# A change to a kernel

A Trainium2 kernel in raw Bass. Each change is traced through the code before it is run; then its result is given, and at the end why.

## The inputs

From the reference program:

~~~python
D_MODEL = 1024
BATCH = 1
SEQ = 256
DEPTH = 1
GRID_W = 64
CTX_LEN = 256
HEAD_DIM = 64
RWKV_WIDTH = D_MODEL
RWKV_HEADS = RWKV_WIDTH // HEAD_DIM
DECAY_LORA = 64
ICLR_LORA = 64
GATE_LORA = 128
GN_EPS = 64e-5
NORM_EPS = 1e-12
CONV_WIDTH = D_MODEL
CONV_GROUPS = CONV_WIDTH // HEAD_DIM
CONV_K = 3
N_EXPERTS = 32
TOP_K = 4
D_FF = D_MODEL
SWIGLU_LIMIT = 7.0
SWIGLU_ALPHA = 1.702
MOE_BLOCK = 256
RMS_EPS = 1e-6
K_OFF = 0
V_OFF = K_OFF + RWKV_WIDTH
DECAY_OFF = V_OFF + RWKV_WIDTH
ICLR_OFF = DECAY_OFF + 2 * DECAY_LORA
STATE_COLS = ICLR_OFF + 2 * ICLR_LORA
R_OFF = STATE_COLS
GLORA_OFF = R_OFF + RWKV_WIDTH
SHIFT_COLS = GLORA_OFF + GATE_LORA
CONV_OFF = SHIFT_COLS
GATE_OFF = CONV_OFF + 3 * CONV_WIDTH
N_IN = GATE_OFF + 2 * D_MODEL
kernel_name = 'hybrid_rwkv7_shortconv_moe_diffusion_block'
~~~

The reference program's inputs, by name, type and shape:

~~~text
x: float32 [1, 256, 1024]
c: float32 [1, 1024]
ctx: float32 [1, 256, 1024]
c_ctx: float32 [1024]
w_ada: float32 [1, 1024, 6144]
b_ada: float32 [1, 6144]
norm_pre_mix: float32 [1, 1024]
norm_post_mix: float32 [1, 1024]
norm_pre_ffn: float32 [1, 1024]
norm_post_ffn: float32 [1, 1024]
w_in: float32 [1, 1024, 8576]
mu_shift: float32 [1, 3456]
w0: float32 [1, 2, 1024]
w_decay_up: float32 [1, 2, 64, 1024]
a0: float32 [1, 2, 1024]
w_iclr_up: float32 [1, 2, 64, 1024]
k_k: float32 [1, 1024]
k_a: float32 [1, 1024]
r_k: float32 [1, 16, 64]
w_gate_up: float32 [1, 128, 1024]
ln_x_w: float32 [1, 1024]
ln_x_b: float32 [1, 1024]
conv_w: float32 [1, 3, 1024]
w_out: float32 [1, 1024, 1024]
w_router: float32 [1, 1024, 32]
b_router: float32 [1, 32]
w_exp_in: float32 [1, 32, 1024, 2048]
b_exp_in: float32 [1, 32, 2048]
w_exp_out: float32 [1, 32, 1024, 1024]
b_exp_out: float32 [1, 32, 1024]
~~~

## The kernel

This version passes the check below. Parts that the changes do not touch are left out, as marked.

~~~python
import itertools
from contextlib import ExitStack, contextmanager
import numpy as np
import concourse.bass as bass
from concourse import mybir
F32 = mybir.dt.float32
F32R = mybir.dt.float32r
I32 = mybir.dt.int32
ALU = mybir.AluOpType
ACT = mybir.ActivationFunctionType
AX = mybir.AxisListType.X
P = 128
D = 1024
KT = D // P
NTOK = 256
T = 2 * NTOK
TT = NTOK // P
GRID_W = 64
C = 64
NC = T // C
NL = NC // 2
NE = 32
HALF = 64
# ... lines 24 to 46 left out
for _name, _w in (("ident", P), ("ones", P), ("heads", P), ("headmean", P), ("before", P), ("slots", P),
                  ("cls", 4), ("who", NE), ("halves", P), ("ebefore", P), ("enum", 1), ("scan0", T), ("scan1", T),
# ... lines 49 to 52 left out
def constants():
# ... lines 54 to 59 left out
    put("ones", 1.0)
# ... lines 61 to 63 left out
    put("before", (p[:, None] < p[None]).astype(np.float32))
    put("slots", np.broadcast_to(p % HALF, (P, P)))
    put("who", (p[:, None] % NE == np.arange(NE)).astype(np.float32))
    put("halves", (p[:, None] // NE % 2 == p[None] // HALF).astype(np.float32))
    put("ebefore", (p[:, None] < np.arange(P)[None] % NE).astype(np.float32))
    put("enum", p[:, None] % NE)
    put("eye", (p[:, None] % C == np.arange(C)[None]).astype(np.float32))
    put("cls", (p[:, None] % 4 == np.arange(4)).astype(np.float32))
    t = np.arange(T)
    put("scan0", (t % C != 0).astype(np.float32)[None])
    put("scan1", (t % C != C - 1).astype(np.float32)[None])
    s, u = (p % C)[:, None], np.arange(C)[None]
    block = s // BLK == u // BLK
    for d in (0, 1):
        later = u > s if d == 0 else u < s
        earlier = u < s if d == 0 else u > s
        put(f"nF{d}", -(later & block).astype(np.float32))
        put(f"eF{d}", (later & ~block).astype(np.float32))
        put(f"nP{d}", -(earlier & block).astype(np.float32))
        put(f"sF{d}", later.astype(np.float32))
        put(f"iF{d}", (later | (u == s)).astype(np.float32))
    return out
class Region:
    def __init__(self, tensor, start, end, more=None):
        self.tensor, self.at, self.end, self.more = tensor, start, end, more
    def take(self, *shape):
        n = int(np.prod(shape))
        if self.at + n > self.end and self.more is not None:
            return self.more.take(*shape)
        v = self.tensor[:, self.at:self.at + n]
        self.at += n
        assert self.at <= self.end, (self.at, self.end)
        if len(shape) == 2:
            v = v.rearrange("p (a b) -> p a b", b=shape[1])
        if len(shape) == 3:
            v = v.rearrange("p (a b c) -> p a b c", b=shape[1], c=shape[2])
        return v
@contextmanager
def phase_semaphores(nc):
    given = []
    def sem(name):
        given.append(nc.alloc_semaphore(name))
        return given[-1]
    yield sem
    nc.clear_and_free_semaphores(given)
    nc.all_engine_barrier()
class Steps:
    def __init__(self, eng, own):
        self.eng, self.own, self.count = eng, own, {}
    def __call__(self, ins, sem=None):
        sem = self.own if sem is None else sem
        self.count[sem.name] = self.count.get(sem.name, 0) + 1
        ins.then_inc(sem, 1)
        self.eng.wait_ge(sem, self.count[sem.name])
SLOTS = 12
RAW = 12
MIXED = 3
ARENA = 41 * 1024 + 768 - RAW * 2048
# ... lines 122 to 132 stand in the diff
        lu_loaded = ctx.enter_context(nc.semaphore("lu_loaded"))
        k = lambda n: cst[:, CONST[n][0]:CONST[n][0] + CONST[n][1]]
        table = sb("table", [P, NJOB + 2, 5])
        jobs, count = sb("jobs", [1, NJOB + 2], I32), sb("count", [1, 1], I32)
# ... lines 137 to 151 stand in the diff
            r = Region(arena, 0, ARENA)
            first = dict(arena=arena, zw=r.take(NSLOT, KT, P), hT=r.take(KT, T), free=r.at)
            mixing(**shared, **first)
            project(**shared, **first)
        experts(**shared)
def mixing_weights(nc, step, k, out, mu):
    for q in range(4):
        nc.vector.tensor_scalar(out(f"q{q}"), mu, k("cls")[:, q:q + 1], None, ALU.mult)
    step(nc.vector.tensor_scalar(out("om"), mu, -1.0, 1.0, ALU.mult, ALU.add))
    nc.vector.tensor_tensor(out("prev"), out("q0"), out("q2"), ALU.add)
    step(nc.vector.tensor_tensor(out("next"), out("q1"), out("q3"), ALU.add))
def qshift(nc, step, z, out, col, done, ctx_tokens=True):
    t0 = NTOK if ctx_tokens else 0
    add = lambda o, i, m, s=None: step(nc.vector.scalar_tensor_tensor(
        out=o, in0=i, scalar=col(m), in1=o, op0=ALU.mult, op1=ALU.add), s)
    if ctx_tokens:
        add(out[:, 1:NTOK], z[:, 0:NTOK - 1], "prev")
        yield
        add(out[:, 0:NTOK - 1], z[:, 1:NTOK], "next")
        yield
    rows = lambda v: v[:, t0:t0 + NTOK].rearrange("p (r w) -> p r w", w=GRID_W)
    o, i = rows(out), rows(z)
    add(o[:, :, 1:GRID_W], i[:, :, 0:GRID_W - 1], "q0")
    yield
    add(o[:, :, 0:GRID_W - 1], i[:, :, 1:GRID_W], "q1")
    yield
    add(out[:, t0 + GRID_W:t0 + NTOK], z[:, t0:t0 + NTOK - GRID_W], "q2")
    yield
    add(out[:, t0:t0 + NTOK - GRID_W], z[:, t0 + GRID_W:t0 + NTOK], "q3", done)
    yield
def mixing(nc, a, k, par, xl, MT, modT, npost, raw, arena, PS, zw, hT, free, cst, zw_loaded, lu_loaded, colv, rowv, **_):
    with ExitStack() as ctx:
        sem = ctx.enter_context(phase_semaphores(nc))
        r = Region(arena, free, ARENA, Region(raw.rearrange("p q n -> p (q n)"), 0, RAW * 2048))
        lu = r.take(3, P)
        mu_sh = r.take(3)
        mx = {m: r.take(3) for m in MIX}
        twT, laT, sgT = r.take(T), r.take(T), r.take(NTOK)
        k_sh, r_sh = r.take(T), r.take(NTOK)
        v_two = [r.take(T) for b in (0, 1)]
        KK, KD = r.take(T), [r.take(T) for d in (0, 1)]
        PC_two = [r.take(2 * NC) for b in (0, 1)]
        cT, tmp, scale = (r.take(KT, 2) for _ in range(3))
        bada, stat, root = r.take(48), r.take(4, 3), r.take(1)
        cu, ct = (r.take(NTOK) for _ in range(2))
        r = r.more
        RH_two = [[r.take(NL, C) for d in (0, 1)] for b in (0, 1)]
        GAT, ZB, ZX = r.take(T), r.take(T), r.take(T)
        gy_two, cv_two = ([r.take(NTOK) for b in (0, 1)] for _ in range(2))
        ys, yc, yq, bo = (r.take(NTOK) for _ in range(4))
        rows = r.take(2, 512)
        early = Region(r.tensor, r.at, r.end)
        TW, CUM = ([r.take(T) for d in (0, 1)] for _ in range(2))
        TEE = r.take(6 * T)
        TA, E1, E2 = ([TEE[:, (i + d) * T:(i + d + 1) * T] for d in (0, 1)] for i in (0, 2, 4))
        AL2, BE2 = ([r.take(NC, 2 * C).rearrange("p c (i t) -> p c i t", i=2) for d in (0, 1)] for _ in range(2))
        AL, BE = ([v[d][:, :, 0, :] for d in (0, 1)] for v in (AL2, BE2))
# ... lines 209 to 254 left out
        S = {n: sem("m_" + n) for n in names}
        order = [list(range(NC)), list(range(NL - 1, -1, -1)) + list(range(NC - 1, NL - 1, -1))]
        H = [slice(C * h, C * h + C) for h in (0, 1)]
        bank = {"c": (0, 1), "a": (3, 5), "b": (4, 6), "m": (3, 4), "n": (5, 6)}
# ... lines 259 to 273 left out
        both = lambda c0, c1: slice(c0, NC + c1 + 1, NC + c1 - c0)
        state = lambda w: PS[:, STATE_BANK[w], 0:2 * C].rearrange("p (d t) -> p d t", t=C)
        block = ctx.enter_context(nc.Block())
        def tile_of(i):
            return xc[:, i, :] if i < TT else xl[:, i - TT, :]
# ... lines 279 to 320 left out
        def _(pool):
# ... lines 322 to 327 left out
            for j in range(KT):
# ... lines 329 to 362 left out
                if j == KT - 1:
                    mod = lambda i: modT[:, i * KT:(i + 1) * KT, 0]
                    step(tt(colv[:, 0, :], mod(2), npost[:, 0, :], ALU.mult))
                    step(ts(colv[:, 1, :], mod(4), 1.0, 1.0, ALU.mult, ALU.add))
                    step(tt(colv[:, 1, :], colv[:, 1, :], npost[:, 1, :], ALU.mult))
                    step(ts(colv[:, 2, :], mod(3), 1.0, 0.0, ALU.mult, ALU.add))
                    step(tt(colv[:, 3, :], mod(5), npost[:, 2, :], ALU.mult))
                    pool.wait_ge(S["z_mm"], NSLOT * KT)
                    for m in range(4):
# ... lines 372 to 374 left out
                        step(tt(gdiag[m % 2], k("ident").unsqueeze(1).broadcast_to([P, 4, P]),
                                colv[:, m // 2 * 3, kt:kt + 4].unsqueeze(2).broadcast_to([P, 4, P]), ALU.mult), S["gdiag_dn"])
# ... lines 377 to 380 left out
        def _(act):
# ... lines 382 to 440 left out
            for kt in range(KT):
                v = hT[:, kt, 0:NTOK]
                step(A(v, v, ACT.Identity, scale=scale[:, kt, 1:2], bias=modT[:, kt, 1:2]), ctx_dn)
# ... lines 444 to 456 left out
            for j in range(KT):
                def halves(job, out, d, b):
                    act.wait_ge(S[f"{job}_mm"], (1 if job == "vt" else 2) * j + d + 1)
                    src = PS[:, b, :].rearrange("p (q n) -> p q n", n=P)
                    to = out.rearrange("p (q e) c -> p q e c", e=2)
                    for h in (0, 1):
                        for e in (0, 1):
                            ins = A(to[H[h], :, e, :], src[H[e], :, H[h]], ACT.Copy)
# ... lines 465 to 534 left out
                step(A(root, k("ones")[:, 0:1], ACT.Sqrt))
# ... lines 536 to 541 left out
        def _(pe):
# ... lines 543 to 571 left out
            def loras(j):
# ... lines 573 to 576 left out
                for i, src in enumerate((twT, laT)):
                    for d in (0, 1):
                        mm(PS[:, LORA_BANK[2 * i + d], :], lu[H[d], i, :], src[H[d], :], start=True, stop=True).then_inc(S["lora_mm"], 1)
# ... lines 580 to 649 left out
            for j in range(KT):
                def run(start, end, m=None):
                    for n in range(start, end):
                        ahead(j + 1, n)
                    if j == KT - 1 and m is not None and m < 4:
# ... lines 655 to 657 left out
                        mm(PS[:, K_BANK, :], k("ones"), gdiag[m % 2].rearrange("p q n -> p (q n)"),
# ... lines 659 to 662 left out
                def product(out, lhsT, rhs, c, at, to, start=True, stop=True):
                    for h in (0, 1):
                        ins = mm(out[H[h ^ to], c, :], lhsT[H[h ^ at], c, :], rhs[H[h ^ at], c, :], start=start, stop=stop)
                    return ins
                def add(out, src, c, at, to, place=None):
                    for h in (0, 1):
                        ins = mm(out[H[h ^ to], c if place is None else place, :], k("ident")[H[h ^ at], H[h ^ at]],
                                 src[H[h ^ at], c, :], start=False, stop=True, skip_group_check=place is not None)
# ... lines 671 to 676 left out
                def readout(c, d, out):
                    if c < NL:
                        return product(out, BE[d][:, NL:NC, :], RH[d], c, 0, 0)
                    for h in (0, 1):
                        ins = mm(out[H[h], c, :], KA[d][H[h], c, :], RH[d][H[h], c - NL, :], start=True, stop=True)
                    return ins
                def flip(job, b, src):
                    for c in range(NC):
                        for d in (0, 1):
                            for h in (0, 1):
                                ins = mm(bk(b, d)[H[h ^ d], c, :], src[d][H[h], c, :], k("ident")[H[h], H[h]], start=True, stop=True)
                    ins.then_inc(S[f"{job}_mm"], 1)
                def wide(banks, lhsT, rhs, c, at, to):
                    out = PS[:, banks[2 * c // NC], c % (NC // 2) * 2 * C:(c % (NC // 2) + 1) * 2 * C].rearrange("p (i t) -> p i t", i=2)
                    for h in (0, 1):
                        ins = mm(out[H[h ^ to]], lhsT[H[h ^ at], c, :], rhs[H[h ^ at]], start=True, stop=True)
# ... lines 693 to 707 left out
                def flat(c):
                    for h in (0, 1):
                        ins = mm(bk("c", 0)[H[h], c, :], BE[0][H[h], c, :], k("ident")[H[h], H[h]], start=True, stop=True)
# ... lines 711 to 826 left out
                            fill(j + 1, m)
                    else:
                        for m in range(28 * n // of, 28 * (n + 1) // of):
                            out_rows(m)
                if j < KT - 1:
                    receptance(j + 1)
                    loras(j + 1)
                if j == KT - 1:
                    pe.wait_ge(S["grow_ev"], 4)
                GAPS = 2 * NC - 2
                gap = 0
                for d in (0, 1):
                    waits(d, "WT_ev", "U0_ev")
                pe.wait_ge(S["Y64_ev"], 2 * j + 1)
                if j < KT - 1:
                    pe.wait_ge(S["ssq_dn"], j + 2)
                for i in range(NC):
                    if i > 0:
                        pe.wait_ge(S["s_dn"], (NC - 1) * j + i)
                        for d in (0, 1):
                            c = order[d][i]
                            for h in (0, 1):
                                ins = mm(state(0)[H[h], d, :], WT[d][H[h], c, :], SS[H[h], d, i - 1, :], start=True, stop=True)
                        ins.then_inc(S["u_mm"], 1)
                        between(gap, GAPS)
                        gap += 1
                    if i == NC - 1:
                        break
                    for d in (0, 1):
                        c = order[d][i]
                        for h in (0, 1):
                            out = state(1)[H[h], d, :]
                            mm(out, KTK[d][H[h], c, :], VT[H[h], c, :], start=d == 0, stop=False, skip_group_check=True)
                    if i > 0:
                        pe.wait_ge(S["un_dn"], (NC - 1) * j + i)
                    for d in (0, 1):
                        c = order[d][i]
                        for h in (0, 1):
                            un = UN if i > 0 else U0
                            ins = mm(state(1)[H[h], d, :], BT[d][H[h], c, :], un[d][H[h], c, :], start=False, stop=True, skip_group_check=True)
                    ins.then_inc(S["s_mm"], 1)
                    between(gap, GAPS)
                    gap += 1
                if j < KT - 1:
                    pe.wait_ge(S["v_dn"], j + 2)
                pe.wait_ge(S["read_dn"], j + 1)
                pe.wait_ge(S["un_dn"], (NC - 1) * (j + 1))
                for c in range(NL):
                    out = PS[:, EPI, c * C:(c + 1) * C]
                    for d in (0, 1):
                        i = order[d].index(NL + c)
                        for h in (0, 1):
                            mm(out[H[h]], SS[H[h], d, i - 1, :], RH[d][H[h], c, :], start=d == 0, stop=False)
                        for h in (0, 1):
                            mm(out[H[h]], UN[d][H[h], NL + c, :], RB[d][H[h], c, :], start=False, stop=False)
                    for h in (0, 1):
                        ins = mm(out[H[h]], VT[H[h], NL + c, :], RK[0][H[h], c, :], start=False, stop=True)
                ins.then_inc(S["y_mm"], 1)
# ... lines 885 to 892 stand in the diff
            prelude = Steps(dve, seq0)
            step = Steps(dve, S["dve_seq"])
            pp = lambda n: par[:, PAR[n], :]
            def modulation(g):
                dve.wait_ge(cols_mm, g + 1)
                src = PS[:, COLS_BANK[min(g, 1)], :].rearrange("p (m n s) -> p n m s", n=4, s=32)[:, :, :, 0:2]
                to = modT[:, g * 16:(g + 1) * 16, :].rearrange("p (n m) s -> p n m s", n=4)
                bias = bada[:, g * 16:(g + 1) * 16].rearrange("p (n m) -> p n m", n=4).unsqueeze(3).broadcast_to([P, 4, 4, 2])
                step(tt(to, src, bias, ALU.add), cols_ev)
            def shared_shift(i, o):
                n = NTOK if i == 2 else T
                dve.wait_ge(shared_om, i + 1)
                for _ in qshift(nc, step, PS[:, SHARED_BANK[i], 0:n], o, lambda m: mx[m][:, i:i + 1], shared_dn, i < 2):
                    pass
            dve.wait_ge(small_in, 64)
            dve.wait_ge(consts_in, 16)
            step(nc.vector.memset(csil, 0.0))
            dve.wait_ge(sig_ready, 1)
            step(tt(csil[:, :, 0:2], tmp, cT, ALU.mult), silu_ready)
            for i in range(4):
                dve.wait_ge(ss_ready, i + 1)
                step(ts(stat[:, i, 1:2], stat[:, i, 0:1], 1.0 / D, EPS, ALU.mult, ALU.add), ms_ready)
            for i in range(4):
                dve.wait_ge(rms_ready, i + 1)
                step(nc.vector.reciprocal(stat[:, i, 1:2], stat[:, i, 2:3]))
                if i >= 2:
                    dve.wait_ge(xt_mm, 2 * (i - 1))
                step(ts(xn[:, i % 2, :], tile_of(i), stat[:, i, 1:2], None, ALU.mult), xn_ready)
                for half in range(2):
                    dve.wait_ge(xt_mm, 2 * i + half + 1)
                    src = PS[:, 3 + half, :].rearrange("p (q t) -> p q t", t=P)
                    step(nc.vector.tensor_copy(hT[:, 4 * half:4 * half + 4, i * P:(i + 1) * P], src), xt_ev)
            for n in ("w0_0", "w0_1", "a0_0", "a0_1"):
                ts(pp("h" + n), pp(n), 0.5, None, ALU.mult)
            ts(pp("hka"), pp("k_a"), 0.5, None, ALU.mult)
            ts(pp("omka"), pp("k_a"), -0.5, 1.0, ALU.mult, ALU.add)
            step(ts(pp("hrk"), pp("r_k"), 0.5, None, ALU.mult))
            for t in "kvr":
                mixing_weights(nc, step, k, lambda n: pp(f"{n}_{t}"), pp(f"mu_{t}"))
            modulation(0)
            step(stt(out=scale, in0=modT[:, KT:2 * KT, :], scalar=1.0, in1=pp("npm").unsqueeze(2).broadcast_to([P, KT, 2]),
                     op0=ALU.add, op1=ALU.mult), scale_dn)
            for kt in range(KT):
                v = hT[:, kt, NTOK:T]
                step(ts(v, v, scale[:, kt, 0:1], modT[:, kt, 0:1], ALU.mult, ALU.add), lat_dn)
            dve.wait_ge(mu_in, 16)
            for q in range(4):
                ts(mx[f"q{q}"], mu_sh, k("cls")[:, q:q + 1], None, ALU.mult)
            prelude(ts(mx["om"], mu_sh, -1.0, 1.0, ALU.mult, ALU.add))
            tt(mx["prev"], mx["q0"], mx["q2"], ALU.add)
            prelude(tt(mx["next"], mx["q1"], mx["q3"], ALU.add))
            def keys(j):
                dve.wait_ge(S["omk_ev"], j + 1)
                yield from qshift(nc, step, PS[:, K_BANK, :], k_sh, lambda m: c_(j, m + "_k"), S["k_dn"])
            def norms(j):
                dve.wait_ge(S["ssq_mm"], j + 1)
                step(ts(KK, PS[:, K_BANK, :], 1e-24, None, ALU.max), S["ssq_dn"])
# ... lines 950 to 1101 left out
                        step(tt(SS[:, :, i, :], state(1), PC[:, w].unsqueeze(2).broadcast_to([P, 2, C]), ALU.mult), S["s_dn"])
                    else:
                        for d in (0, 1):
                            at = d * NC + order[d][i]
                            step(stt(out=SS[:, d, i, :], in0=state(1)[:, d, :], scalar=PC[:, at:at + 1], in1=kept[:, d, :],
                                     op0=ALU.mult, op1=ALU.add), S["s_dn"] if d else None)
                    between(2 if i < 4 else 3)
                for _ in others:
                    pass
            centre(KT - 1)
            spread(KT - 1)
            merge(KT - 1)
NOSLOT = 1024.0
ROWS = (0, 1, 2, 7)
def project(nc, a, k, par, xl, MT, modT, npost, raw, raw_in, arena, PS, zw, cst, zw_loaded, table, jobs, count, bin_,
            bin_loaded, rowv, colv, gT, take, hgT, r2, bsel, **_):
    with ExitStack() as ctx:
        sem = ctx.enter_context(phase_semaphores(nc))
        r = Region(arena, NSLOT * KT * P, ARENA)
        wo = zw.rearrange("p s k c -> p (s k c)").rearrange("p (q n) -> p q n", n=D)
        rows = [r.take(D) for _ in range(3)]
        sq = r.take(D)
        st = r.take(2, 8)
        xT = [r.take(KT, P) for i in range(TT)]
        wr1, wr2, part = r.take(KT, NE), r.take(KT, NE), r.take(TT, D)
        wr = r.take(KT, NE)
        br = r.take(NE)
        lg, ex, sel, eq, cn, pos, gg = (r.take(TT, NE) for _ in range(7))
        sel2 = sq[:, 0:TT * P].rearrange("p (i n) -> p i n", n=P)
        more, rank, inside, base = r.take(1), r.take(EXTRA), r.take(EXTRA), r.take(EXTRA)
        pT = r.take(TT, P)
        first = r.take(1)
        m8 = r.take(TT, 8)
        H = [slice(HALF * h, HALF * h + HALF) for h in (0, 1)]
        GU, HG = 4, 6
        names = ["take0_dn", "bsel0_dn", "ga0_mm", "hg0_ev", "b0_mm", "in_small", "wr_dn", "base_mm", "base_dn", "mix_mm", "part_dn", "ss_ev", "ms_dn", "sd_ev", "x1_dn", "ss2_ev", "ms2_dn",
                 "sd2_ev", "r2_dn", "xt_mm", "xt_ev", "xt1_ev", "lg_mm", "negm_dn", "ex_ev", "sel_dn", "pos_mm", "g_dn",
                 "gt_mm", "gt_ev", "dve_seq", "act_seq", "pool_seq", "more_dn", "start_mm", "pos_dn", "pt_mm", "pt_ev",
                 "inside_dn", "extra_mm"]
        XT = ((0, 1), (2, 7))
        S = {n: sem("c_" + n) for n in names}
        block = ctx.enter_context(nc.Block())
        @block.sync
        def _(sp):
            sp.dma_start(wr, a["w_router"].rearrange("(q p) n -> p q n", p=P)).then_inc(S["in_small"], 16)
            sp.dma_start(br, a["b_router"].partition_broadcast(P)).then_inc(S["in_small"], 16)
            sp.dma_start(bin_, a["b_exp_in"]).then_inc(bin_loaded, 16)
            for s in range(SLOTS):
                sp.dma_start(raw[:, s, :], a["w_exp"][s]).then_inc(raw_in[s], 16)
        @block.gpsimd
        def _(pool):
            tt = nc.gpsimd.tensor_tensor
            step = Steps(pool, S["pool_seq"])
            wide = lambda n: colv[:, n, :].unsqueeze(2).broadcast_to([P, KT, NE])
            pool.wait_ge(S["in_small"], 32)
            step(tt(wr2, wr, wide(2), ALU.mult), S["wr_dn"])
            step(tt(wr1, wr, wide(1), ALU.mult), S["wr_dn"])
        @block.tensor
        def _(pe):
            mm = nc.tensor.matmul
            def gather_some(kts):
                for kt in kts:
                    for i in range(TT):
                        for h in range(2):
                            ins = mm(PS[H[h], HG, kt * HALF:(kt + 1) * HALF], xl[:, i, kt * P + HALF * h:kt * P + HALF * (h + 1)],
                                     take[:, i, :], start=i == 0, stop=i == TT - 1)
                return ins
            pe.wait_ge(zw_loaded[KT - 1], 16 * (KT + 1))
            for i in range(TT):
                for n in range(2):
                    ins = mm(PS[:, MIXED + 2 * i + n, :], MT[:, KT - 1, i * P:(i + 1) * P], wo[:, KT - 1, n * 512:(n + 1) * 512],
                             start=False, stop=True, skip_group_check=True)
# ... lines 1174 to 1187 stand in the diff
                        ins.then_inc(S["xt_mm"], 1)
            for i in range(TT):
                pe.wait_ge(S["xt1_ev"] if i else S["xt_ev"], 2)
                for kt in range(KT):
                    ins = mm(PS[:, 3 * (1 - i), 0:NE], xT[i][:, kt, :], wr1[:, kt, :], start=kt == 0, stop=kt == KT - 1)
                ins.then_inc(S["lg_mm"], 1)
            pe.wait_ge(bin_loaded, 16)
            pe.wait_ge(S["bsel0_dn"], 1)
            for g in range(2):
# ... lines 1197 to 1204 stand in the diff
                if n == 0:
                    mm(PS[:, 1, NE:2 * NE], k(w0), sel[:, 0, :], start=True, stop=False)
                    mm(PS[:, 1, NE:2 * NE], k(w1), sel[:, 1, :], start=False, stop=True)
                else:
                    mm(PS[:, 1, 2 * NE:2 * NE + 1], sel2[:, 0, :], k("ones")[:, 0:1], start=True, stop=False)
                    ins = mm(PS[:, 1, 2 * NE:2 * NE + 1], sel2[:, 1, :], k("ones")[:, 0:1], start=False, stop=True)
            ins.then_inc(S["pos_mm"], 1)
# ... lines 1212 to 1219 stand in the diff
            ins.then_inc(S["gt_mm"], 1)
            pe.wait_ge(S["take0_dn"], 1)
            gather_some(range(0, KT // 2))
            pe.wait_ge(S["pos_dn"], 1)
            pe.wait_ge(S["gt_ev"], 1)
            for i in range(TT):
                ins = nc.tensor.transpose(PS[0:NE, 7, (TT + i) * P:(TT + i + 1) * P], pos[:, i, :], k("ident"))
            ins.then_inc(S["pt_mm"], 1)
            gather_some(range(KT // 2, KT)).then_inc(S["ga0_mm"], 1)
            pe.wait_ge(S["inside_dn"], 1)
            pe.wait_ge(S["pt_ev"], 1)
            for i in range(TT):
                o = PS[:, 3, 16 + i * EXTRA:16 + (i + 1) * EXTRA]
                mm(o, pT[0:NE, i, :], inside[0:NE, :], start=True, stop=False)
                mm(o, k("ones")[0:NE, :], base[0:NE, :], start=False, stop=True)
            for i in range(TT):
                o = PS[:, 3, 16 + (TT + i) * EXTRA:16 + (TT + i + 1) * EXTRA]
                mm(o, gT[0:NE, i, :], inside[0:NE, :], start=True, stop=True)
            mm(PS[0:1, 3, 128:128 + EXTRA], k("enum")[0:NE, :], inside[0:NE, :], start=True, stop=True).then_inc(S["extra_mm"], 1)
        @block.scalar
        def _(act):
            A = nc.scalar.activation
            step = Steps(act, S["act_seq"])
            for i in range(TT):
                act.wait_ge(S["part_dn"], i + 1)
                step(A(sq.rearrange("p (b n) -> p b n", b=2), PS[:, MIXED + 2 * i:MIXED + 2 * i + 2, :], ACT.Square, accum_out=st[:, i, 0:1]), S["ss_ev"])
                act.wait_ge(S["ms_dn"], i + 1)
                step(A(st[:, i, 2:3], st[:, i, 1:2], ACT.Sqrt), S["sd_ev"])
            for i in range(TT):
                act.wait_ge(S["x1_dn"], i + 1)
                step(A(sq, xl[:, i, :], ACT.Square, accum_out=st[:, i, 3:4]), S["ss2_ev"])
                if i == 0:
                    for b in range(2):
                        act.wait_ge(S["xt_mm"], b + 1)
                        step(A(xT[0][:, 4 * b:4 * b + 4, :], PS[:, XT[0][b], :].rearrange("p (q n) -> p q n", n=P), ACT.Copy), S["xt_ev"])
                act.wait_ge(S["ms2_dn"], i + 1)
                step(A(st[:, i, 5:6], st[:, i, 4:5], ACT.Sqrt), S["sd2_ev"])
            for i in range(TT):
                act.wait_ge(S["negm_dn"], i + 1)
                step(A(ex[:, i, :], lg[:, i, :], ACT.Exp, bias=st[:, i, 6:7]), S["ex_ev"])
            act.wait_ge(S["gt_mm"], 1)
            step(A(gT[0:NE], PS[0:NE, 7, 0:NTOK].rearrange("p (i n) -> p i n", n=P), ACT.Copy), S["gt_ev"])
# ... lines 1262 to 1268 stand in the diff
        def _(dve):
            tt, ts, stt = nc.vector.tensor_tensor, nc.vector.tensor_scalar, nc.vector.scalar_tensor_tensor
            step = Steps(dve, S["dve_seq"])
            two = lambda v: v.rearrange("p (b n) -> p b n", b=2)
# ... lines 1273 to 1287 stand in the diff
                if i == 0:
                    for b in range(2):
                        dve.wait_ge(S["xt_mm"], 2 + b + 1)
                        step(nc.vector.tensor_copy(xT[1][:, 4 * b:4 * b + 4, :], PS[:, XT[1][b], :].rearrange("p (q n) -> p q n", n=P)), S["xt1_ev"])
                dve.wait_ge(S["sd2_ev"], i + 1)
                step(nc.vector.reciprocal(r2[:, i, :], st[:, i, 5:6]), S["r2_dn"])
            ts(bsel, k("halves"), k("who")[:, 0:1], None, ALU.mult).then_inc(S["bsel0_dn"], 1)
            for i in range(TT):
                dve.wait_ge(S["lg_mm"], i + 1)
                step(stt(out=lg[:, i, :], in0=PS[:, 3 * (1 - i), 0:NE], scalar=r2[:, i, :], in1=br, op0=ALU.mult, op1=ALU.add))
                step(nc.vector.max(m8[:, i, :], lg[:, i, :]))
                step(ts(st[:, i, 6:7], m8[:, i, 0:1], -1.0, None, ALU.mult), S["negm_dn"])
                fourth = m8[:, i, TOPK - 1:TOPK]
                step(ts(eq[:, i, :], lg[:, i, :], fourth, None, ALU.is_equal))
                step(ts(sel[:, i, :], lg[:, i, :], fourth, None, ALU.is_gt))
                step(nc.vector.tensor_tensor_scan(cn[:, i, :], k("ones")[:, 0:NE], eq[:, i, :], 0.0, ALU.mult, ALU.add))
                step(nc.vector.reduce_sum(st[:, i, 7:8], sel[:, i, :], axis=AX))
                step(ts(cn[:, i, :], cn[:, i, :], st[:, i, 7:8], float(TOPK), ALU.add, ALU.is_le))
                step(tt(eq[:, i, :], eq[:, i, :], cn[:, i, :], ALU.mult))
                step(tt(sel[:, i, :], sel[:, i, :], eq[:, i, :], ALU.add))
                step(nc.vector.tensor_copy(sel2[:, i, :].rearrange("p (q n) -> p q n", n=NE),
                                           sel[:, i, :].unsqueeze(1).broadcast_to([P, P // NE, NE])), S["sel_dn"])
            nc.vector.memset(table[:, :, :], 0.0)
            step(nc.vector.memset(jobs[:, :], 0))
            c = PS[:, 1, 2 * NE:2 * NE + 1]
            dve.wait_ge(S["pos_mm"], 1)
            step(ts(more[0:P], c, float(HALF), None, ALU.is_gt))
            for b in (2, 3):
                step(stt(out=more[0:P], in0=c, scalar=float(b * HALF), in1=more[0:P], op0=ALU.is_gt, op1=ALU.add),
                     S["more_dn"] if b == 3 else None)
            for i in range(TT):
                dve.wait_ge(S["ex_ev"], i + 1)
                step(tt(ex[:, i, :], ex[:, i, :], sel[:, i, :], ALU.mult))
                step(nc.vector.reduce_sum(st[:, i, 7:8], ex[:, i, :], axis=AX))
                step(nc.vector.reciprocal(st[:, i, 7:8], st[:, i, 7:8]))
                step(ts(gg[:, i, :], ex[:, i, :], st[:, i, 7:8], None, ALU.mult), S["g_dn"] if i == TT - 1 else None)
            for i in range(TT):
                p = pos[:, i, :]
                step(stt(out=p, in0=PS[:, 1, i * NE:(i + 1) * NE], scalar=-NOSLOT, in1=sel[:, i, :], op0=ALU.add, op1=ALU.mult))
                step(ts(p, p, NOSLOT, None, ALU.add), S["pos_dn"] if i == TT - 1 else None)
            for i in range(TT):
                ins = ts(take[:, i, :], k("slots")[:, 0:HALF], pos[:, i, 0:1], r2[:, i, :], ALU.is_equal, ALU.mult)
            ins.then_inc(S["take0_dn"], 1)
            dve.wait_ge(S["start_mm"], 1)
            w = slice(0, P)
            step(ts(first[0:1], PS[0:1, 3, 0:1], float(NE - 2), None, ALU.add))
            step(nc.vector.tensor_copy(count[:, :], first[0:1]))
            step(nc.vector.tensor_copy(first[w], PS[w, 2, 0:1]))
            step(ts(rank[w], k("slots")[w, 0:EXTRA], first[w], None, ALU.subtract))
            step(ts(base[w], rank[w], 0.0, None, ALU.is_ge))
            step(stt(out=inside[w], in0=rank[w], scalar=more[w], in1=base[w], op0=ALU.is_lt, op1=ALU.mult))
            step(ts(rank[w], rank[w], -float(HALF), -float(HALF), ALU.mult, ALU.add))
            step(tt(base[w], rank[w], inside[w], ALU.mult), S["inside_dn"])
            for i in range(TT):
                nc.vector.tensor_copy(table[:, 0:NE, i], pos[:, i, :])
                nc.vector.tensor_copy(table[:, 0:NE, TT + i], gg[:, i, :])
# ... lines 1344 to 1349 stand in the diff
            step(nc.vector.tensor_copy(jobs[:, NE:NJOB], PS[0:1, 3, 128:128 + EXTRA]))
def experts(nc, a, k, xl, MT, raw, raw_in, PS, table, jobs, count, bin_, bin_loaded, rowv, gT, colv, take, hgT, r2, bsel, **_):
    with ExitStack() as ctx:
        sem = ctx.enter_context(phase_semaphores(nc))
        sb = lambda n, s, dt=F32: ctx.enter_context(nc.sbuf_tensor(n, s, dt))[tuple(slice(None) for _ in s)]
        aT = sb("actT", [P, 4, P])
        gs, us, sg, ac = (sb(n, [P, 512]) for n in ("gate_half", "up_half", "sig_half", "act"))
        y, bout = sb("y", [P, 512]), sb("bout", [NE, D])
        back, backT = sb("back", [P, TT, P]), sb("backT", [P, TT, P])
        cur, now = sb("cur", [P, 1, 5]), sb("now", [P, 1, 5])
        st = sb("st", [P, 2, 4])
        h2 = MT.rearrange("p k t -> p (k t)").rearrange("p (i n) -> p i n", n=D)
        w_used = [sem(f"e_used{s}") for s in range(SLOTS)]
        names = ["cur_dn", "take_dn", "bsel_dn", "b_mm", "ga_mm", "hg_ev", "gate_dn", "gu_rd", "sig_ev", "up_dn", "act_dn",
                 "at_mm", "at_ev", "y_mm", "y_ev", "back_dn", "bt_mm", "bt_ev", "sc_mm", "cleared", "ss_ev", "ms_dn", "sd_ev",
                 "out_dn", "out_in", "bout_in", "dve_seq", "act_seq"]
        S = {n: sem("e_" + n) for n in names}
        H = [slice(HALF * h, HALF * h + HALF) for h in (0, 1)]
        GU, HG, TR = 4, 6, 7
        Y = HG
        halves_of = lambda v: v.rearrange("p (b n) -> p b n", b=2)
        block = ctx.enter_context(nc.Block())
        load = lambda eng: eng.value_load(count[0:1, 0:1], min_val=NE - 2, max_val=NJOB - 3)
        @block.sync
        def _(sp):
            sp.dma_start(bout, a["b_exp_out"]).then_inc(S["bout_in"], 16)
            m = load(sp)
            def fetch(e, s):
                src = a["w_exp"][bass.ds(e * SLOTS + s, 1)].rearrange("o p n -> p (o n)")
                sp.dma_start(raw[:, s, :], src).then_inc(raw_in[s], 16)
            sp.wait_ge(w_used[0], 1)
            fetch(sp.value_load(jobs[0:1, 1:2], min_val=0, max_val=NE - 1), 0)
            def job(i, last):
                e = sp.value_load(jobs[0:1, bass.ds(i + 1, 1)], min_val=0, max_val=NE - 1)
                for s in range(1, KT):
                    sp.wait_ge(w_used[s], i + 1)
                    fetch(e, s)
                if not last:
                    after = sp.value_load(jobs[0:1, bass.ds(i + 2, 1)], min_val=0, max_val=NE - 1)
                    sp.wait_ge(w_used[0], i + 2)
                    fetch(after, 0)
                for s in range(KT, SLOTS):
                    sp.wait_ge(w_used[s], i + 1)
                    fetch(e, s)
            with sp.Fori(0, m) as i:
                job(i, False)
            job(m, True)
            sp.wait_ge(S["out_dn"], TT)
            for i in range(TT):
                sp.dma_start(a["out"][i * P:(i + 1) * P, :], h2[:, i, :]).then_inc(S["out_in"], 16)
            sp.wait_ge(S["out_in"], 16 * TT)
        @block.tensor
        def _(pe):
            mm = nc.tensor.matmul
            m = load(pe)
            def gather():
                for kt in range(KT):
                    for i in range(TT):
                        for h in range(2):
                            ins = mm(PS[H[h], HG, kt * HALF:(kt + 1) * HALF], xl[:, i, kt * P + HALF * h:kt * P + HALF * (h + 1)],
                                     take[:, i, :], start=i == 0, stop=i == TT - 1)
                ins.then_inc(S["ga_mm"], 1)
            def bias():
                for g in range(2):
                    for h in range(2):
                        ins = mm(PS[H[h], GU + g, :], bsel[H[g], H[h]], bin_[H[g], :], start=True, stop=False, skip_group_check=True)
                ins.then_inc(S["b_mm"], 1)
            def into(s):
                for g in range(2):
                    for h in range(2):
                        cols = slice(g * FF + h * 512, g * FF + (h + 1) * 512)
                        ins = mm(PS[H[h], GU + g, :], hgT[:, s, :], raw[:, s, cols], start=False, stop=s == KT - 1, skip_group_check=True)
                return ins.then_inc(w_used[s], 1)
            def scatter():
                for m in range(TT):
                    for h in range(2):
                        ins = mm(PS[:, 2 * m + h, :], backT[H[h], m, :], y[H[h], :], start=False, stop=True, skip_group_check=True)
# ... lines 1427 to 1434 left out
            for i in range(TT):
                for g in range(2):
                    mm(PS[:, 2 * i + g, :], gT[0:NE, i, :], bout[:, g * 512:(g + 1) * 512], start=True, stop=True)
            def job(i, last):
# ... lines 1439 to 1462 left out
                for q in range(4):
                    pe.wait_ge(raw_in[KT + q], i * 16 + 16)
                    for h in range(2):
                        for m in range(2):
                            cols = slice(h * D + m * 512, h * D + (m + 1) * 512)
                            ins = mm(PS[H[m], Y, :], aT[:, q, H[h]], raw[:, KT + q, cols], start=q == 0 and h == 0,
# ... lines 1469 to 1481 left out
        def _(act):
# ... lines 1483 to 1486 left out
            def hg_copy(j):
                act.wait_ge(S["ga_mm"], j + 1)
                for q in range(KT):
                    ins = A(hgT[:, q, :], PS[:, HG, q * HALF:(q + 1) * HALF], ACT.Identity, scale=colv[:, 1, q:q + 1], bias=colv[:, 2, q:q + 1])
# ... lines 1491 to 1516 left out
        def _(dve):
            tt, ts, stt = nc.vector.tensor_tensor, nc.vector.tensor_scalar, nc.vector.scalar_tensor_tensor
            m = load(dve)
            def taken():
                for m in range(TT):
                    ins = ts(take[:, m, :], k("slots")[:, 0:HALF], cur[:, 0, m:m + 1], r2[:, m, :], ALU.is_equal, ALU.mult)
# ... lines 1523 to 1566 left out
            for i in range(TT):
# ... lines 1568 to 1571 left out
                step(tt(h2[:, i, :], h2[:, i, :], xl[:, i, :], ALU.add), S["out_dn"])
# ... lines 1573 to 1614 left out
~~~

## The check

Each version is built for the chip and then run in the instruction-level simulator with its race detector on. The run must end, and the outputs must be finite and agree with the reference within bounds. A version can fail by a data race, a semaphore race, a deadlock, NaN or inf, wrong values, a read of memory that it has not written, or a refusal by the build. The simulator fills memory that was never written with NaN and refuses most reads of bytes that still belong to an earlier tile. The race detector takes semaphore waits and drains, with what follows from them, as order. Queue order serves between TensorE's matmuls and transposes, except in the row-tile case below; on another engine it does not order a compute instruction's write after an earlier compute instruction's read, whatever the distance. It also counts as data races, when nothing orders them, two engines on one PSUM bank and 32-partition quadrant, reads included; two matmuls from different row tiles of one tiling mode into one bank and quadrant; and two Pool instructions in which different Q7 cores both read or both write the same 16 partitions, the cores being counted from each operand's start partition. A wait on an engine's compute instruction covers its earlier compute instructions. Most reads of SBUF or PSUM bytes last written under another tensor's name are refused, padding included.

## Change 1, to the kernel above

~~~diff
--- before.py
+++ after.py
@@ -122,11 +122,12 @@
 def build(nc, a):
     with ExitStack() as ctx:
         sb = lambda n, s, dt=F32: ctx.enter_context(nc.sbuf_tensor(n, s, dt))
+        modT, gT, take = sb("modT", [P, 48, 2]), sb("gT", [P, TT, P]), sb("take", [P, TT, HALF])
+        raw = sb("raw", [P, RAW, 2048])[:, :, :]
         cst = sb("cst", [P, NCONST])
         par = sb("par", [P, NPAR, KT])
         xl = sb("xl", [P, TT, D])
         MT = sb("MT", [P, KT, NTOK])
-        modT = sb("modT", [P, 48, 2])
         npost = sb("npost", [P, 3, KT])
         PS = ctx.enter_context(nc.psum_tensor("PS", [P, 8, 512], F32))
         zw_loaded = [ctx.enter_context(nc.semaphore(f"zw_loaded{s}")) for s in range(NSLOT)]
@@ -137,15 +138,14 @@
         bin_ = sb("bin", [P, 512])[:, :]
         bin_loaded = ctx.enter_context(nc.semaphore("bin_loaded"))
         rowv = sb("rowv", [P, 1, D])
-        colv, gT = sb("colv", [P, 4, KT]), sb("gT", [P, TT, P])
-        take, hgT, r2 = sb("take", [P, TT, HALF]), sb("hgT", [P, KT, HALF])[:, :, :], sb("r2", [P, TT, 1])
+        colv = sb("colv", [P, 4, KT])
+        hgT, r2 = sb("hgT", [P, KT, HALF])[:, :, :], sb("r2", [P, TT, 1])
         bsel = sb("bsel", [P, P])[:, :]
         shared = dict(table=table, jobs=jobs, count=count, bin_=bin_, bin_loaded=bin_loaded, rowv=rowv, colv=colv, gT=gT,
                       take=take, hgT=hgT, r2=r2, bsel=bsel,
                       nc=nc, a=a, k=k, par=par, xl=xl, MT=MT[:, :, :],
                       modT=modT, npost=npost, PS=PS, cst=cst,
                       zw_loaded=zw_loaded, lu_loaded=lu_loaded)
-        raw = sb("raw", [P, RAW, 2048])[:, :, :]
         raw_in = [ctx.enter_context(nc.semaphore(f"raw_in{q}")) for q in range(RAW)]
         shared.update(raw=raw, raw_in=raw_in)
         with nc.sbuf_tensor("arena", [P, ARENA], F32) as arena:
@@ -885,8 +885,6 @@
                 if j == KT - 1:
                     mean(j)
                     var_and_bonus(j)
-                    for _ in range(11):
-                        mm(PS[:, 1, :], k("ones"), k("scan0"), start=True, stop=True)
         @block.vector
         def _(dve):
             tt, ts, stt = nc.vector.tensor_tensor, nc.vector.tensor_scalar, nc.vector.scalar_tensor_tensor
@@ -1174,14 +1172,13 @@
                 ins.then_inc(S["mix_mm"], 1)
             pe.wait_ge(S["wr_dn"], 1)
             for kt in range(KT):
-                ins = mm(PS[:, 0, 0:NE], k("ones"), wr2[:, kt, :], start=kt == 0, stop=kt == KT - 1)
+                ins = mm(PS[:, 7, 0:NE], k("ones"), wr2[:, kt, :], start=kt == 0, stop=kt == KT - 1)
             ins.then_inc(S["base_mm"], 1)
-            for _ in range(4):
-                mm(PS[:, 1, :], k("ones"), k("scan0"), start=True, stop=True)
-            pe.wait_ge(S["base_dn"], 1)
             pe.wait_ge(S["wr_dn"], 2)
             for i in range(TT):
                 pe.wait_ge(S["x1_dn"], i + 1)
+                if i == TT - 1:
+                    pe.wait_ge(S["base_dn"], 1)
                 for kt in range(KT):
                     ins = nc.tensor.transpose(PS[:, XT[i][kt // 4], (kt % 4) * P:(kt % 4 + 1) * P], xl[:, i, kt * P:(kt + 1) * P], k("ident"))
                     if kt % 4 == 3:
@@ -1197,8 +1194,6 @@
                 for h in range(2):
                     ins = mm(PS[H[h], GU + g, :], bsel[H[g], H[h]], bin_[H[g], :], start=True, stop=False, skip_group_check=True)
             ins.then_inc(S["b0_mm"], 1)
-            for _ in range(7):
-                mm(PS[:, 2, :], k("ones"), k("scan0"), start=True, stop=True)
             pe.wait_ge(S["sel_dn"], 2)
             mm(PS[:, 1, 0:NE], k("before"), sel[:, 0, :], start=True, stop=True)
             for n, (w0, w1) in enumerate((("ones", "before"), ("ones", "ones"))):
@@ -1212,8 +1207,6 @@
             pe.wait_ge(S["more_dn"], 1)
             mm(PS[:, 2, 0:1], k("ebefore")[0:NE, :], more[0:NE, :], start=True, stop=True)
             mm(PS[0:1, 3, 0:1], more[0:NE, :], k("ones")[0:NE, 0:1], start=True, stop=True).then_inc(S["start_mm"], 1)
-            for _ in range(3):
-                mm(PS[:, 0, :], k("ones"), k("scan0"), start=True, stop=True)
             pe.wait_ge(S["g_dn"], 1)
             for i in range(TT):
                 ins = nc.tensor.transpose(PS[0:NE, 7, i * P:(i + 1) * P], gg[:, i, :], k("ident"))
@@ -1262,7 +1255,7 @@
             act.wait_ge(S["pt_mm"], 1)
             step(A(pT[0:NE], PS[0:NE, 7, NTOK:2 * NTOK].rearrange("p (i n) -> p i n", n=P), ACT.Copy), S["pt_ev"])
             act.wait_ge(S["ga0_mm"], 1)
-            for q in range(KT):
+            for q in range(0, KT, 2):
                 ins = A(hgT[:, q, :], PS[:, HG, q * HALF:(q + 1) * HALF], ACT.Identity, scale=colv[:, 1, q:q + 1], bias=colv[:, 2, q:q + 1])
             ins.then_inc(S["hg0_ev"], 1)
         @block.vector
@@ -1273,15 +1266,16 @@
             for i in range(TT):
                 dve.wait_ge(S["mix_mm"], i + 1)
                 step(tt(two(part[:, i, :]), PS[:, MIXED + 2 * i:MIXED + 2 * i + 2, :], two(rows[0]), ALU.mult), S["part_dn"])
-            dve.wait_ge(S["in_small"], 32)
-            dve.wait_ge(S["base_mm"], 1)
-            step(tt(br, br, PS[:, 0, 0:NE], ALU.add), S["base_dn"])
             for i in range(TT):
                 dve.wait_ge(S["ss_ev"], i + 1)
                 step(ts(st[:, i, 1:2], st[:, i, 0:1], 1.0 / D, EPS, ALU.mult, ALU.add), S["ms_dn"])
                 dve.wait_ge(S["sd_ev"], i + 1)
                 step(nc.vector.reciprocal(st[:, i, 1:2], st[:, i, 2:3]))
                 step(stt(out=xl[:, i, :], in0=part[:, i, :], scalar=st[:, i, 1:2], in1=xl[:, i, :], op0=ALU.mult, op1=ALU.add), S["x1_dn"])
+                if i == 0:
+                    dve.wait_ge(S["in_small"], 32)
+                    dve.wait_ge(S["base_mm"], 1)
+                    step(tt(br, br, PS[:, 7, 0:NE], ALU.add), S["base_dn"])
             for i in range(TT):
                 dve.wait_ge(S["ss2_ev"], i + 1)
                 step(ts(st[:, i, 4:5], st[:, i, 3:4], 1.0 / D, EPS, ALU.mult, ALU.add), S["ms2_dn"])
@@ -1344,6 +1338,10 @@
             nc.vector.tensor_copy(table[w, 0:NE, 2 * TT], k("who")[w])
             nc.vector.tensor_copy(table[w, NE:NJOB, 2 * TT], inside[w])
             nc.vector.tensor_copy(jobs[:, 0:NE], k("slots")[0:1, 0:NE])
+            dve.wait_ge(S["ga0_mm"], 1)
+            for q in range(1, KT, 2):
+                ins = ts(hgT[:, q, :], PS[:, HG, q * HALF:(q + 1) * HALF], colv[:, 1, q:q + 1], colv[:, 2, q:q + 1], ALU.mult, ALU.add)
+            ins.then_inc(S["hg0_ev"], 1)
             dve.wait_ge(S["extra_mm"], 1)
             for m in range(2 * TT):
                 nc.vector.tensor_copy(table[:, NE:NJOB, m], PS[:, 3, 16 + m * EXTRA:16 + (m + 1) * EXTRA])
~~~

### Trace

1. The hunks in diff order.
 - `modT`, `gT`, `take` and `raw` are allocated earlier, with the same names and shapes.
 - `colv`, `hgT` and `r2` are split out, also unchanged. The old `raw` line goes.
 - At the end of `mixing`, 11 matmuls into bank 1 are removed.
 - In `project` on TensorE, the router base moves from bank 0 to bank 7, 4 filler matmuls into bank 1 go, and the `base_dn` wait moves to i == 1.
 - 7 filler matmuls into bank 2 go.
 - 3 filler matmuls into bank 0 go.
 - ScalarE copies only q = 0, 2, 4, 6 of `hgT` from bank HG.
 - VectorE computes `br` after `x1_dn` of i = 0, reading bank 7.
 - VectorE gains q = 1, 3, 5, 7 of `hgT` from bank HG, plus a second increment of `hg0_ev`.

2. Allocation. Each moved tensor keeps its shape and name, and all of them live in the outer `ExitStack`, so the sum of bytes does not change. `arena` still opens last. `shared.update(raw=raw, ...)` comes after the new definition, and `shared` reads `gT` and `take` after they exist. Start addresses shift by whole fp32 elements, so alignment holds. This closes.

3. Fillers removed. Is any filler result read, or does a later matmul rely on a bit it set?
 - Bank 1 columns 0:32 are written by `mm(PS[:, 1, 0:NE], k("before"), ..., start=True, stop=True)`.
 - Columns 32:64 and column 64 each begin with `start=True`.
 - Bank 2 column 0 and bank 3 column 0 are written with `start=True` before `start_mm`.
 - Bank 0 columns 0:32 are written by the router product of i = 1, also from kt == 0.
 No printed reader touches a column that only a filler wrote. The fillers carried no increment and no wait of their own, so no semaphore value changes.

4. Bank 7 for the base. The writer is `mm(PS[:, 7, 0:NE], k("ones"), wr2[:, kt, :], start=kt == 0, ...)` for kt 0..7, then `base_mm` = 1. The reader is `tt(br, br, PS[:, 7, 0:NE], ALU.add)` after `wait_ge(S["base_mm"], 1)`. The `part` products read banks 3 to 6, so bank 7 is free then. Could the i = 1 transposes into XT[1] = (2, 7) hit it while VectorE reads? TensorE waits for `x1_dn` 2 and then `base_dn` 1, and `base_dn` is incremented on the `br` add itself. The read is therefore complete before the first transpose into bank 7. The i = 0 transposes use banks 0 and 1, which the base no longer touches. Closed by the moved wait.

5. Could this moved wait hang?
 - VectorE, i = 0: it waits for `ss_ev` 1, then `sd_ev` 1, then gives `x1_dn` = 1, then waits for `in_small` 32 and `base_mm` 1.
 - `base_mm` needs only `mix_mm`'s matmuls and `wr_dn` 1, which Pool gives after `in_small` 32 alone.
 - VectorE then gives `base_dn` = 1, waits for `ss_ev` 2, and gives `x1_dn` = 2.
 - TensorE i = 0 waits for `x1_dn` 1; i = 1 waits for 2, then `base_dn` 1.
 ScalarE's first loop needs only `part_dn` and `ms_dn`. There is no cycle. `br` is next read by VectorE in the `lg` step, long after the `Steps` wait on the add.

6. `lg` for i = 0 goes to bank 3 and for i = 1 to bank 0. Bank 0 held the transposes read by ScalarE, and TensorE waits for `xt_ev` 2 before either product. The change leaves that order in place.

7. Now the `hgT` split. HG = 4, 6 gives `HG = 6`. The gather writes `PS[H[h], HG, kt * HALF:(kt + 1) * HALF]` for kt 0..7, columns 0 to 511, exactly one 2 KiB bank, and ends in `ga0_mm` = 1. The new VectorE form is `colv[:, 1, q] * x + colv[:, 2, q]`, the same affine as ScalarE's. Operands are one PSUM input, two fp32 pointer scalars and an SBUF output, which is legal. The `hgT` columns written by the two engines are disjoint.

8. `hg0_ev` now receives one increment from each engine, 2 in total. No printed line waits on it, and the phase semaphores are cleared after the block ends. No printed wait can be met by the wrong increment.

9. Does waiting for `ga0_mm` on VectorE hang? The second half of the gather needs `take0_dn`, `pos_dn` and `gt_ev`. VectorE gives `take0_dn` and `pos_dn` earlier in its stream; `gt_ev` needs `gt_mm`, which needs `g_dn`, also earlier. `pt_mm` is given before the gather's end. `ga0_mm` therefore arrives, and `extra_mm` needs only `inside_dn` and `pt_ev`. No hang.

10. Question: can ScalarE and VectorE read bank 6 at the same time?
 - ScalarE: `act.wait_ge(S["pt_mm"], 1)`, the `pT` copy with `pt_ev`, `act.wait_ge(S["ga0_mm"], 1)`, then q = 0 reads columns 0:64, q = 2 reads 128:192, q = 4 reads 256:320, q = 6 reads 384:448, over all 128 partitions.
 - VectorE: `dve.wait_ge(S["ga0_mm"], 1)`, then q = 1 reads 64:128, q = 3 reads 192:256, q = 5 reads 320:384, q = 7 reads 448:512, over the same partitions.
 Columns are disjoint, but bank and all four quadrants are the same.

11. Look for an ordering edge. Toward VectorE, the last ScalarE facts it can know come through `ga0_mm`: `gt_ev` was waited on by TensorE before it. `pt_ev` reaches TensorE only after `ga0_mm`, and VectorE's `extra_mm` wait, which would carry it, stands after its four reads. Even `pt_ev` precedes ScalarE's reads. Toward ScalarE, its last wait is `ga0_mm`, issued by TensorE before any VectorE read of bank 6. `hg0_ev` is waited on by neither. Both streams are released by the same increment, with no edge either way.

12. The Trainium skill's PSUM page says any pairing of two different engines in one bank and quadrant collides, a ScalarE read with a VectorE read included, even at disjoint columns. The check counts this as a data race, reads included. The suspicion does not close.

13. Weighing. The moves of allocation, of the base and of its wait hold, and removing fillers alters no value that is read. The eight reads of bank 6 on two engines, after the one wait on `ga0_mm`, lack order on every schedule. They compute right values otherwise, so the forecast is a data race in the form of a PSUM bank conflict in `project`.

Verdict before the run: it fails with a data race (chance of passing: 4 in 100).

### Result

The version failed with a data race.

~~~text
PsumBankConflict: PSUM bank conflict (core 0): Activation READ(PS) and the earlier DVE READ(PS) both use PSUM bank 6, partitions 0-31, and nothing orders them: the earlier instruction is DVE instruction #941 and engine Activation is only synchronized with DVE instructions through #922.
Prior Instruction I-12469 : DVE TensorScalarPtr out=[dt.float32@hgT_set+448:[[512, 128], [1, 64]]] in=[dt.float32@PS_set+3520:[[4096, 128], [1, 64]], dt.float32@colv_set+15:[[32, 128], [1, 1]], dt.float32@colv_set+23:[[32, 128], [1, 1]]] op0=AluOpType.mult reverse0=False op1=AluOpType.add reverse1=False apply_transpose=False is_tensor_scalar_addr=False is_scalar_tensor_tensor=False is_tensor_tensor_scan=False negate_second_output=False  update:S[c_hg0_ev]++1
Current Instruction I-12306 : ACT Activation wait:S[c_ga0_mm]>=1 out=[dt.float32@hgT_set:[[512, 128], [1, 64]]] in=[dt.float32@PS_set+3072:[[4096, 128], [1, 64]], dt.float32@colv_set+16:[[32, 128], [1, 1]], dt.float32@colv_set+8:[[32, 128], [1, 1]], 0] func=ActivationFunctionType.Identity 
~~~

## Trying a fix

Steps 10 to 12 found this. DVE #941 is q = 7 (`hgT_set+448`, `PS_set+3520`); the Activation read at `PS_set+3072` is q = 0, ordered only through #922, the last `take` write. VectorE must wait for ScalarE's `hg0_ev` before reading bank 6.

~~~diff
--- before.py
+++ after.py
@@ -1340,4 +1340,5 @@
             nc.vector.tensor_copy(jobs[:, 0:NE], k("slots")[0:1, 0:NE])
             dve.wait_ge(S["ga0_mm"], 1)
+            dve.wait_ge(S["hg0_ev"], 1)
             for q in range(1, KT, 2):
                 ins = ts(hgT[:, q, :], PS[:, HG, q * HALF:(q + 1) * HALF], colv[:, 1, q:q + 1], colv[:, 2, q:q + 1], ALU.mult, ALU.add)
~~~

ScalarE increments `hg0_ev` on its q = 6 read, which covers q = 0, 2 and 4, so all four precede VectorE's reads. VectorE's own increment comes after the wait and cannot satisfy or race it. ScalarE needs only `pt_mm` and `ga0_mm` there, neither of which depends on the later VectorE lines, so no cycle arises. A second fault hidden by the first, in the moved base or the removed matmuls, is the remaining risk; none shows in the code. Chance of passing: 92 in 100.

The patched version passed the check.

The pass confirms that the race is gone and that two increments of `hg0_ev` are accepted. The patch cures the fault, though it was not run on a chip. It gives up the overlap of the two halves' reads, while the split of the work stays. The added wait already implies the `ga0_mm` wait kept above it. "VectorE must wait for ScalarE's `hg0_ev`" is too strong: ScalarE waiting for VectorE's reads would also order them.

## Why change 1 failed

The deciding rule, two engines on one bank and quadrant with reads included, comes from the check, the message and the Trainium skill's PSUM page. Before the change ScalarE alone read the gathered bank, all eight q in one loop, so `ga0_mm` had one reader to release. A chip is exposed too: that page measured collisions of ScalarE reads with VectorE reads, with an error and wrong data, when the accesses overlap. Whether these short reads overlap was not run.

The trace in hindsight. The forecast was right. Steps 10 and 11 decided it, and step 12 supplied the rule. Step 11 has one false phrase, "before any VectorE read of bank 6". VectorE had already read banks 5 and 6 in the `part` product for i = 1, since `MIXED + 2 * i` = 5; the phrase holds only for the new q reads, and the finding stands. The patched version keeps the moved allocations, the bank 7 base with its later `base_dn` wait, the removed fillers and the split of the q loop. Its pass settles for the simulator the doubts of steps 2 to 6.

To carry over. When two engines access PSUM, as when an evacuation is split between ScalarE and VectorE, compare bank and 32-partition quadrant rather than columns. Where both match, look for an order between the two engines' accesses, reads included, given directly or through a chain of waits, because a shared producer wait alone orders neither against the other.
